# A change to a kernel

A Trainium2 kernel in Tile for eight cores. Each change is traced through the code before it is run; then its result is given, and at the end why.

## The inputs

From the reference program:

~~~python
D_MODEL = 1024
BATCH = 1
SEQ = 256
DEPTH = 4
CHUNK = 64
Q_BLOCK = 128
N_MIXERS = 3
RMS_EPS = 1e-6
NEG_INF = -1e30
SB_HEADS = 16
SB_HEAD_DIM = 64
MLA_HEADS = 16
MLA_NOPE = 64
MLA_ROPE = 32
MLA_V = 64
MLA_Q_RANK = 384
MLA_KV_RANK = 256
ROPE_THETA = 10000.0
SWA_Q_HEADS = 16
SWA_KV_HEADS = 4
SWA_HEAD_DIM = 64
SWA_WINDOW = 128
SWA_WINDOW_CHUNKS = SWA_WINDOW // CHUNK
SWA_KEYS = SWA_WINDOW_CHUNKS * CHUNK
REL_BUCKETS = 32
REL_MAX_DIST = 128
FFN_HIDDEN = -(-8 * D_MODEL // (3 * 256)) * 256
N_SB = (DEPTH + 2) // 3
N_MLA = (DEPTH + 1) // 3
N_SWA = DEPTH // 3
kernel_name = 'interleaved_stickbreak_mla_swa_sink_trunk'
_drawn_inputs = setup_float32
def setup_float32(seed: int = 0) -> dict:
    key = jax.random.key(0)
    ks = iter(jax.random.split(key, 32))
    def w(shape, fan_in):
        return jax.random.normal(next(ks), shape, jnp.float32) * fan_in ** -0.5
    def gain(shape):
        return 1.0 + 0.02 * jax.random.normal(next(ks), shape, jnp.float32)
    def small(shape, s=0.02):
        return s * jax.random.normal(next(ks), shape, jnp.float32)
    D = D_MODEL
    swa_qkv_w = (SWA_Q_HEADS + 2 * SWA_KV_HEADS) * SWA_HEAD_DIM
    return {
        'x': jax.random.normal(next(ks), (BATCH, SEQ, D), jnp.float32),
        'attn_norm': gain((DEPTH, D)),
        'ffn_norm': gain((DEPTH, D)),
        'final_norm': gain((D,)),
        'rel_bias': small((REL_BUCKETS, SWA_Q_HEADS), 0.5),
        'sb_w_qkv': w((N_SB, D, 3 * SB_HEADS * SB_HEAD_DIM), D),
        'sb_w_o': w((N_SB, SB_HEADS * SB_HEAD_DIM, D), SB_HEADS * SB_HEAD_DIM),
        'mla_w_down': w((N_MLA, D, MLA_Q_RANK + MLA_KV_RANK + MLA_ROPE), D),
        'mla_q_norm': gain((N_MLA, MLA_Q_RANK)),
        'mla_kv_norm': gain((N_MLA, MLA_KV_RANK)),
        'mla_w_uq': w((N_MLA, MLA_Q_RANK, MLA_HEADS * (MLA_NOPE + MLA_ROPE)), MLA_Q_RANK),
        'mla_w_ukv': w((N_MLA, MLA_KV_RANK, MLA_HEADS * (MLA_NOPE + MLA_V)), MLA_KV_RANK),
        'mla_w_o': w((N_MLA, MLA_HEADS * MLA_V, D), MLA_HEADS * MLA_V),
        'swa_w_qkv': w((N_SWA, D, swa_qkv_w), D),
        'swa_b_qkv': small((N_SWA, swa_qkv_w)),
        'swa_sinks': small((N_SWA, SWA_Q_HEADS), 0.5),
        'swa_w_o': w((N_SWA, SWA_Q_HEADS * SWA_HEAD_DIM, D), SWA_Q_HEADS * SWA_HEAD_DIM),
        'swa_b_o': small((N_SWA, D)),
        'ffn_w_gate': w((DEPTH, D, FFN_HIDDEN), D),
        'ffn_w_up': w((DEPTH, D, FFN_HIDDEN), D),
        'ffn_w_down': w((DEPTH, FFN_HIDDEN, D), FFN_HIDDEN),
    }
def setup_float32(seed=0):
    import zlib
    import numpy as np
    out = dict(_drawn_inputs(seed))
    spreads = {}
    factors = {'final_norm': 9.047,
     'mla_q_norm': 8.0,
     'mla_kv_norm': 8.0,
     'swa_b_qkv': 21.956,
     'swa_sinks': 64.0,
     'swa_b_o': 22.312,
     'rel_bias': 6.766}
    for name, (base, spread) in spreads.items():
        noise = np.random.default_rng([zlib.crc32(name.encode()), seed]).standard_normal(out[name].shape)
        drawn = base * np.exp(spread * noise) if base else spread * noise
        out[name] = __import__('jax').numpy.asarray(drawn.astype(out[name].dtype))
    for name, factor in factors.items():
        out[name] = (out[name] * factor).astype(out[name].dtype)
    return out
def setup_inputs():
    return {k: jnp.asarray(v).astype(jnp.bfloat16) for k, v in setup_float32(0).items()}
~~~

## The kernel

This version passes the check below. Parts that the changes do not touch are left out, as marked.

~~~python
import contextlib
import math
from collections import deque
import numpy as np
import ml_dtypes
import concourse.bass as bass
from concourse import mybir
BF = mybir.dt.bfloat16
F32 = mybir.dt.float32
HF = mybir.dt.float16
ACT = mybir.ActivationFunctionType
ALU = mybir.AluOpType
AX = mybir.AxisListType
ALL8 = ("core_a", "core_b", "hbm")
NEG = -1e30
GROUPS = [list(range(8))]
def input_shard_spec():
    return {
        "ffn_norm": (None, ALL8),
        "final_norm": (ALL8,),
        "rel_bias": (None, ALL8),
        "sb_w_o": (None, None, ALL8),
# ... lines 23 to 32 left out
def _t5_bucket(rel):
    nb, max_exact = 16, 8
    n = np.abs(rel)
    n_safe = np.maximum(n, 1).astype(np.float32)
    large = max_exact + (np.log(n_safe / max_exact) / math.log(128 / max_exact) * (nb - max_exact)).astype(np.int32)
    large = np.minimum(large, nb - 1)
    return np.where(rel > 0, nb, 0) + np.where(n < max_exact, n, large)
# ... lines 40 to 66 left out
def kernel(tc, ins, outs):
    nc = tc.nc
    with contextlib.ExitStack() as es:
        _Kernel(tc, ins, outs, es).build()
class _Event:
    time = None
class _Proc:
    def __init__(self, gen, clock):
        self.gen, self.clock, self.req, self.t = gen, clock, None, clock
class _Engine:
    def __init__(self, plan, eng, name):
        self.plan, self.eng, self.name = plan, eng, name
    def __getattr__(self, fn):
        call = getattr(self.eng, fn)
        def issue(*args, **kw):
            inst = call(*args, **kw)
            out = kw.get("out", args[0] if args else None)
            n = 1
            for d in list(out.shape)[1:]:
                n *= d
            if self.name == "PE":
                us = max(25, n * 0.53) / 1000
                if fn == "matmul" and args[1].dtype == F32:
                    us *= 4
            elif self.name == "DVE":
                us = (100 + n) / 960
            elif self.name == "ACT":
                us = (130 + n) / 1400
            else:
                us = 0.1
            self.plan.op(self.name, us, inst)
            return inst
        return issue
LAT = {"PE": 0.2, "DVE": 0.14, "ACT": 0.16, "POOL": 0.1, "SP": 0.1}
class _Kernel:
    def op(self, eng, us, inst):
        p = self.cur
        s = max(p.t + (LAT[p.eng] if p.eng not in (None, eng) else 0.0), self.free[eng])
        p.t = self.free[eng] = s + us
        p.eng = eng
        if eng in ("DVE", "ACT"):
            self.anchors.append((p.t, inst))
    def spawn(self, gen):
        p = _Proc(gen, self.cur.t + LAT[self.cur.eng] if self.cur is not None and self.cur.eng else 0.0)
        self.procs.append(p)
        self.step(p, p.clock)
    def step(self, p, now):
        prev, self.cur = getattr(self, "cur", None), p
        p.t, p.eng = now, None
        try:
            p.req = next(p.gen)
        except StopIteration:
            p.req = None
            self.procs.remove(p)
        if p.eng is not None:
            p.clock = max(p.t + LAT[p.eng], getattr(p, "arrive", 0.0))
        else:
            p.clock = max(p.clock, now)
        self.cur = prev
    def start_of(self, p):
        r = p.req
        if isinstance(r, _Event):
            return None if r.time is None else max(p.clock, r.time)
        if callable(r):
            return max(p.clock, r())
        return max(p.clock, self.free[r])
    def run(self):
        while self.procs:
            c = [(x, i) for i, x in enumerate(map(self.start_of, self.procs)) if x is not None]
            assert c, [p.req for p in self.procs]
            now, i = min(c)
            self.step(self.procs[i], now)
    def __init__(self, tc, ins, outs, es):
        self.tc, self.nc, self.ins, self.out = tc, tc.nc, ins, outs[0]
        nc = tc.nc
        self.free = {e: 0.0 for e in ("PE", "DVE", "ACT", "POOL", "SP", "DMA")}
        self.procs, self.anchors, self.cur = [], [], None
        self.vec, self.act = _Engine(self, nc.vector, "DVE"), _Engine(self, nc.scalar, "ACT")
        self.pe = _Engine(self, nc.tensor, "PE")
        self.mm = self.pe.matmul
        self.loaded = {}
        cb_np, cf_np = _constants()
        self.cb_d = nc.inline_tensor(cb_np, name="cb_const")
        self.cf_d = nc.inline_tensor(cf_np, name="cf_const")
        self.W = es.enter_context(tc.sbuf_pool(name="wts", bufs=1))
        self.C = es.enter_context(tc.sbuf_pool(name="cst", bufs=1))
        self.G = es.enter_context(tc.sbuf_pool(name="gat", bufs=1))
        self.S = es.enter_context(tc.sbuf_pool(name="act", bufs=2))
        self.S1 = es.enter_context(tc.sbuf_pool(name="act1", bufs=1))
        self.P = es.enter_context(tc.psum_pool(name="ps", bufs=4))
        self.D = es.enter_context(tc.tile_pool(name="dram", bufs=1, space=bass.MemoryType.DRAM))
        es.enter_context(tc.manual_schedule())
        self.es = es
        self.st = [dict(), dict()]
        self.queue = deque()
        self.w = {}
    def ld(self, tile_ap, src):
        return self.nc.sync.dma_start(out=tile_ap, in_=src)
    def add(self, us, name, fn):
        self.queue.append((us, name, fn))
    def load_ev(self, name):
        return self.loaded.setdefault(name, _Event())
    def loader(self):
        lead = 0.5
        while self.queue:
            yield lambda: max(self.free["DMA"] - lead, self.free["SP"])
            now = self.cur.t
            us, name, fn = self.queue.popleft()
            insts = fn()
            if not isinstance(insts, (list, tuple)):
                insts = [insts]
            after = None
            for t, inst in reversed(self.anchors[-400:]):
                if t <= now and (after is None or t > after[0]):
                    after = (t, inst)
            if after is not None:
                self.tc.add_manual_dep(
                    insts[0].ins, after[1].ins.name,
                    mybir.DependencyInfo(mybir.DependencyClass.Sync, mybir.DependencyReason.DATA), reason="paced load")
            self.cur.eng = "SP"
            self.free["SP"] = now + 0.1
            self.cur.t = now + 0.1
            self.free["DMA"] = max(now + 1.0, self.free["DMA"]) + us
            if not any(n == name for _, n, _ in self.queue):
                self.load_ev(name).time = self.free["DMA"] + 0.9
    def plan_loads(self):
        W, C, ins, w, ld, add = self.W, self.C, self.ins, self.w, self.ld, self.add
        pid, kv = self.pid, self.pid // 2
        def tile(name, pool, shape, dt=BF, tag=None):
            if name not in w:
                w[name] = pool.tile(shape, dt, name=tag or name)
            return w[name]
        def qkv(j):
            name = f"qkv{j}"
            for s in (1, 0, 2):
                add(1.5, name, lambda s=s: ld(tile(name, W, [128, 8, 384], tag="sbqkv")[:, :, s * 128:(s + 1) * 128],
                    ins["sb_w_qkv"][j, :, bass.ds(pid * 128 + s * 1024, 128)].rearrange("(k p) c -> p k c", p=128)))
        def wo(l, src):
            for h in range(2):
                add(0.73, f"wo{l}", lambda h=h: ld(tile(f"wo{l}", W, [128, 8, 128])[:, h * 4:h * 4 + 4, :],
                    src[h * 512:h * 512 + 512, :].rearrange("(k p) c -> p k c", p=128)))
        def gu(l):
            for hk in range(2):
                for nm in ("gate", "up"):
                    add(1.0, f"gu{l}", lambda hk=hk, nm=nm: ld(tile(f"{nm}{l}", W, [128, 8, 352], tag=f"{nm}{l % 3}")[:, hk * 4:hk * 4 + 4, :],
                        ins[f"ffn_w_{nm}"][l, hk * 512:hk * 512 + 512, :].rearrange("(k p) c -> p k c", p=128)))
        def dn(l):
            v = ins["ffn_w_down"][l]
            for u in range(2):
                add(0.73, f"dn{l}", lambda u=u: ld(tile(f"wd{l}", W, [128, 2, 1024], tag=f"wd{l % 3}")[:, u, :], v[u * 128:u * 128 + 128, :]))
            add(0.55, f"dn{l}", lambda: ld(tile(f"wt{l}", W, [96, 1024], tag=f"wt{l % 3}")[:], v[256:352, :]))
        def small(us, name, key, pool, shape, dt, sub, src):
            add(us, name, lambda: ld(sub(tile(key, pool, shape, dt)), src))
        qkv(0)
        small(0.36, "own", "xin", C, [128, 2, 128], BF, lambda a: a[:], ins["x"][0, :, bass.ds(pid * 128, 128)].rearrange("(a p) c -> p a c", p=128))
        G9 = [128, 9]
        small(0.22, "own", "gains", C, G9, BF, lambda a: a[:, 0:4], ins["attn_norm"][:, bass.ds(pid * 128, 128)].rearrange("l p -> p l"))
        small(0.22, "own", "gains", C, G9, BF, lambda a: a[:, 4:8], ins["ffn_norm"][:, :].rearrange("l p -> p l"))
        small(0.06, "own", "gains", C, G9, BF, lambda a: a[:, 8:9], ins["final_norm"][:].rearrange("(p o) -> p o", o=1))
        wo(0, ins["sb_w_o"][0])
        gu(0)
        dn(0)
        nb = self.cb_d.shape[1]
        small(0.7, "cst", "cb2", C, [128, nb - 512], BF, lambda a: a[:], self.cb_d[:, 512:nb])
        small(0.4, "mw", "wukv", W, [128, 2, 256], BF, lambda a: a[:], ins["mla_w_ukv"][0].rearrange("(k p) c -> p k c", p=128))
        for k in range(3):
            small(0.3, "mw", "wuq", W, [128, 3, 2, 128], BF, lambda a, k=k: a[:, k, :, 0:96],
                  ins["mla_w_uq"][0, k * 128:(k + 1) * 128, :].rearrange("p (h c) -> p h c", h=2))
        small(0.1, "mw", "mg", C, [128, 5], BF, lambda a: a[:, 0:3], ins["mla_q_norm"][0].rearrange("(k p) -> p k", p=128))
        small(0.1, "mw", "mg", C, [128, 5], BF, lambda a: a[:, 3:5], ins["mla_kv_norm"][0].rearrange("(k p) -> p k", p=128))
        small(0.75, "mw", "cf", C, [128, 512], F32, lambda a: a[:], self.cf_d[:, :])
        for hk in range(4):
            add(0.96, "wdn", lambda hk=hk: ld(tile("wdn", W, [128, 8, 672])[:, hk * 2:hk * 2 + 2, :],
                ins["mla_w_down"][0, hk * 256:hk * 256 + 256, :].rearrange("(k p) c -> p k c", p=128)))
        wo(1, ins["mla_w_o"][0])
        gu(1)
        dn(1)
        bqkv = ins["swa_b_qkv"]
        C3 = [128, 3]
        small(0.05, "sws", "bsw", C, C3, BF, lambda a: a[:, 0:1], bqkv[0, bass.ds(pid * 128, 128)].rearrange("(p o) -> p o", o=1))
        small(0.05, "sws", "bsw", C, C3, BF, lambda a: a[0:64, 1:2], bqkv[0, bass.ds(kv * 64 + 1024, 64)].rearrange("(p o) -> p o", o=1))
        small(0.05, "sws", "bsw", C, C3, BF, lambda a: a[64:128, 1:2], bqkv[0, bass.ds(kv * 64 + 1024, 64)].rearrange("(p o) -> p o", o=1))
        small(0.05, "sws", "bsw", C, C3, BF, lambda a: a[:, 2:3], ins["swa_b_o"][:, :].rearrange("o p -> p o"))
        small(0.05, "sws", "bv", C, [128, 64], BF, lambda a: a[:], bqkv[0, bass.ds(kv * 64 + 1280, 64)].partition_broadcast(128))
        small(0.05, "sws", "snk", C, [128, 2], BF, lambda a: a[:], ins["swa_sinks"][0].partition_broadcast(128))
        small(0.05, "sws", "relb", C, [32, 2], BF, lambda a: a[:], ins["rel_bias"][:, :])
        WS = [128, 8, 256]
        qs = ins["swa_w_qkv"]
        for c0, n, src, us in ((128, 64, kv * 64 + 1024, 0.73), (192, 64, kv * 64 + 1280, 0.73), (0, 128, pid * 128, 1.46)):
            small(us, "wsw", "wsw", W, WS, BF, lambda a, c0=c0, n=n: a[:, :, c0:c0 + n],
                  qs[0, :, bass.ds(src, n)].rearrange("(k p) c -> p k c", p=128))
        wo(2, ins["swa_w_o"][0])
        gu(2)
        dn(2)
        qkv(1)
        wo(3, ins["sb_w_o"][1])
        gu(3)
        small(0.1, "gfin", "gfin", C, [128, 128], BF, lambda a: a[:], ins["final_norm"][:].partition_broadcast(128))
        dn(3)
    def bcast(self, dst, src, pat="R p f -> S p R f", kind="repeat", us=0.75):
        s = next(self.semi)
        inc = self.cc.remote_dma_broadcast_einops(dst[:], src, remote_sem=s, **{kind: pat})
        self.cc.wait_inc(s, inc, acquire=[dst[:]])
        self.op("POOL", 0.1, None)
        p = self.cur
        self.free["DMA"] = max(p.t + 0.4, self.free["DMA"]) + us
        p.arrive = self.free["DMA"] + 0.3
    def ps(self, t):
        return self.P.tile([128, 512], F32, name=f"ps{t}")
    def stats(self, k, t, src, ev, gcol):
        S, s = self.S, self.st[t]
        xr = S.tile([128, 128], F32, name=f"xr{t}")
        yield "DVE"
        self.vec.tensor_tensor(out=xr[:], in0=src, in1=s["x"][:], op=ALU.add)
        s["x"] = xr
        yield "ACT"
        sq = S.tile([128, 128], BF, name=f"sq{t}")
        self.act.activation(sq[:], xr[:], ACT.Square)
        yield "PE"
        pt = self.ps(t)
        self.mm(pt[0:1, 0:128], self.onec[:, 0:1], sq[:], start=True, stop=True)
        yield "DVE"
        row = S.tile([1, 128], F32, name=f"row{t}")
        self.vec.tensor_copy(row[:], pt[0:1, 0:128])
        yield "POOL"
        self.bcast(self.RW[k][t], row[:], "R p f -> S (R p) f", us=0.02)
        if gcol is not None:
            self.spawn(self.gained(t, gcol))
        yield "PE"
        pt = self.ps(t)
        rw = self.RW[k][t]
        self.mm(pt[:, 0:128], self.ones8[:, 0:128], rw[:], start=True, stop=True)
        self.mm(pt[:, 128:129], rw[:], self.ones8[:, 0:1], start=True, stop=True)
        yield "ACT"
        ln = S.tile([128, 129], F32, name=f"ln{t}")
        self.act.activation(ln[:], pt[:, 0:129], ACT.Ln, scale=1.0 / 1024, bias=self.eps[:])
        r = S.tile([128, 129], F32, name=f"r{k}{t}")
        self.act.activation(r[:], ln[:], ACT.Exp, scale=-0.5)
        s["r"] = r
        self.done(ev)
    def gained(self, t, col):
        yield "DVE"
        xg = self.S.tile([128, 128], F32, name=f"xgr{t}")
        self.vec.tensor_scalar(xg[:], self.st[t]["x"][:], col, None, op0=ALU.mult)
        self.st[t]["xg"] = xg
    def done(self, ev):
        ev.time = self.cur.t + LAT[self.cur.eng]
    def gain(self, l, k):
        return self.gf[:, k * 4 + l:k * 4 + l + 1]
    def start(self):
        nc, C, ins = self.nc, self.C, self.ins
        nc.scalar.preload_act_table_set("natural_log_exp_and_others")
        cb = C.tile([128, 512], BF, name="cb")
        self.ld(cb[:, 0:128], self.cb_d[:, 0:128])
        xn = [C.tile([128, 1024], BF, name=f"xn{t}") for t in range(2)]
        for t in range(2):
            self.ld(xn[t][:], ins["x"][0, t * 128:t * 128 + 128, :])
        g0 = C.tile([128, 8], BF, name="g0")
        nc.scalar.dma_start(out=g0[:], in_=ins["attn_norm"][0].rearrange("(k p) -> p k", p=128))
        nc.scalar.dma_start(out=cb[:, 128:512], in_=self.cb_d[:, 128:512])
        pid = nc.sync.partition_id()
        self.pid = pid
        self.ident, self.sbmask, self.tri, self.full8 = [cb[:, i * 128:(i + 1) * 128] for i in range(4)]
        self.free["DMA"] = 4.0
        self.free["ACT"] = 1.4
        self.free["SP"] = 1.5
        self.plan_loads()
        self.ones8 = C.tile([8, 129], F32, name="ones8")
        onef = C.tile([128, 128], F32, name="onef")
        self.onec = C.tile([128, 128], BF, name="onec")
        self.eps = C.tile([128, 1], F32, name="eps")
        for tl, val in ((self.eps, 1e-6), (onef, 1.0), (self.ones8, 1.0), (self.onec, 1.0)):
            nc.vector.memset(tl[:], val)
        G = self.G
        self.XG = [[G.tile([128, 8, 128], HF, name=f"xg{k}{t}") for t in range(2)] for k in range(2)]
        self.RW = [[G.tile([8, 128], F32, name=f"rw{k}{t}") for t in range(2)] for k in range(2)]
        self.OG = [G.tile([128, 8, 128], HF, name=f"og{t}") for t in range(2)]
        self.DG = [G.tile([128, 8, 128], HF, name=f"dg{t}") for t in range(2)]
        self.FG = [G.tile([128, 8, 65], F32, name=f"fg{t}") for t in range(2)]
        self.X0 = [C.tile([128, 8, 128], HF, name=f"x0{t}") for t in range(2)]
        self.Qz = [C.tile([128, 2, 128], HF, name=f"qz{t}") for t in range(2)]
        self.Vz = [[C.tile([128, 384], HF, name=f"vz{k}{t}") for t in range(2)] for k in range(2)]
        self.KR = [C.tile([128, 128], F32, name=f"kr{t}") for t in range(2)]
        for t in range(2):
            nc.gpsimd.memset(self.Qz[t][:], 0.0)
            nc.gpsimd.memset(self.KR[t][:], 1.0)
            for k in range(2):
                nc.gpsimd.memset(self.Vz[k][t][:], 0.0)
        shared = [a[:] for k in self.XG for a in k] + [a[:] for k in self.RW for a in k] + [a[:] for a in self.OG]
        shared += [a[:] for a in self.DG] + [a[:] for a in self.FG]
        self.cc = self.es.enter_context(self.tc.collective(replica_groups=GROUPS, shared_outs=shared, sems=60))
        self.semi = iter(self.cc.sems)
        self.identh = C.tile([128, 128], HF, name="identh")
        self.identf = C.tile([128, 128], F32, name="identf")
        self.g0f = C.tile([128, 8], F32, name="g0f")
        self.gf = C.tile([128, 9], F32, name="gf")
        self.xn, self.onef, self.g0 = xn, onef, g0
        self.rev = [[[_Event(), _Event()] for t in range(2)] for l in range(4)]
        self.kvev = [[_Event(), _Event()] for l in range(4)]
        self.ownev = [_Event(), _Event()]
        self.prepev = [_Event() for _ in range(4)]
        nc.vector.tensor_copy(self.identf[:], self.ident)
    def init_x(self, t):
        S, xn = self.S, self.xn
        self.cur.clock = 3.5 + t
        self.spawn(self.init_r(t))
        yield "PE"
        pt = self.P.tile([128, 8, 128], BF, name=f"ps{t}")
        for k in range(8):
            self.pe.transpose(pt[:, k, :], xn[t][:, k * 128:(k + 1) * 128], self.ident)
        if t == 0:
            yield "DVE"
            self.vec.tensor_copy(self.g0f[:], self.g0[:])
        yield "DVE"
        x0 = self.X0[t]
        for a, b in ((0, 3), (3, 5)):
            self.vec.tensor_tensor(out=x0[:, a:b, :], in0=pt[:, a:b, :],
                                   in1=self.g0f[:, a:b].unsqueeze(2).to_broadcast([128, b - a, 128]), op=ALU.mult)
        self.cur.t -= 0.7
        for k in range(5, 8):
            self.act.activation(x0[:, k, :], pt[:, k, :], ACT.Copy, scale=self.g0f[:, k:k + 1])
    def init_r(self, t):
        S, C = self.S, self.C
        self.cur.clock = 3.2 + t
        yield "ACT"
        junk = self.S1.tile([128, 1024], BF, name="junk")
        ssq = C.tile([128, 1], F32, name=f"ssq{t}")
        self.act.activation(junk[:], self.xn[t][:], ACT.Square, accum_out=ssq[:])
        yield "ACT"
        ln = C.tile([128, 1], F32, name=f"ln0{t}")
        self.act.activation(ln[:], ssq[:], ACT.Ln, scale=1.0 / 1024, bias=self.eps[:])
        r = self.S.tile([128, 129], F32, name=f"r0{t}")
        self.act.activation(r[:, 128:129], ln[:], ACT.Exp, scale=-0.5)
        yield "DVE"
        dg = C.tile([128, 128], F32, name=f"dg0{t}")
        self.vec.tensor_scalar(dg[:], self.identf[:], r[:, 128:129], None, op0=ALU.mult)
        yield "PE"
        pr = self.ps(t)
        self.mm(pr[:, 0:128], self.onef[:], dg[:], start=True, stop=True)
        yield "ACT"
        self.act.copy(r[:, 0:128], pr[:, 0:128])
        self.st[t]["r"] = r
        self.done(self.rev[0][0][t])
    def own_x(self):
        yield self.load_ev("own")
        yield "DVE"
        self.vec.tensor_copy(self.gf[:], self.w["gains"][:])
        self.vec.tensor_copy(self.identh[:], self.ident)
        for t in range(2):
            yield "PE"
            px = self.P.tile([128, 128], BF, name=f"ps{t}")
            self.pe.transpose(px[:], self.w["xin"][:, t, :], self.ident)
            yield "ACT"
            xr = self.S.tile([128, 128], F32, name=f"xr{t}")
            self.act.copy(xr[:], px[:])
            self.st[t]["x"] = xr
            yield from self.gained(t, self.gain(0, 1))
            self.done(self.ownev[t])
    def acc(self, out, w, x, start=True, stop=True):
        for r in range(8):
            self.mm(out, w(r), x(r), start=(start and r == 0), stop=(stop and r == 7), skip_group_check=True)
    def vout(self, vz):
        return vz[:].rearrange("p (h c) -> p h c", h=2)[:, :, 0:64]
    def send_o(self, t, po):
        yield "ACT"
        om = self.S.tile([128, 128], HF, name=f"om{t}")
        self.act.copy(om[:], po[:, 0:128])
        yield "POOL"
        self.bcast(self.OG[t], om[:])
    def softmax_av(self, t, pl, n, vts, sink):
        S, mm, vec, act = self.S1, self.mm, self.vec, self.act
        nk = n // 128
        yield "DVE"
        nm = S.tile([128, 2], F32, name=f"nm{t}")
        vec.tensor_reduce(nm[:], pl, AX.X, ALU.max, negate=True)
        self.free["DVE"] += n * 2 / 960
        self.cur.t = self.free["DVE"]
        if sink is not None:
            vec.tensor_tensor(out=nm[:], in0=nm[:], in1=sink[:], op=ALU.min)
        yield "ACT"
        sm = S.tile([128, 2], F32, name=f"sm{t}")
        p = S.tile([128, 2, 256], HF, name=f"p{t}")
        for h in range(2):
            act.activation(p[:, h, 0:n], pl[:, h, :], ACT.Exp, bias=nm[:, h:h + 1], accum_out=sm[:, h:h + 1])
        if sink is not None:
            d = S.tile([128, 2], F32, name=f"sd{t}")
            vec.tensor_tensor(out=d[:], in0=nm[:], in1=sink[:], op=ALU.subtract)
            self.cur.eng = "ACT"
            se = S.tile([128, 2], F32, name=f"se{t}")
            act.activation(se[:], d[:], ACT.Exp)
        yield "DVE"
        if sink is not None:
            vec.tensor_tensor(out=sm[:], in0=sm[:], in1=se[:], op=ALU.add)
        ri = S.tile([128, 2], F32, name=f"ri{t}")
        vec.reciprocal(ri[:], sm[:])
        pn = S.tile([128, 2, 256], HF, name=f"pn{t}")
# ... lines 463 to 465 left out
        pt = self.P.tile([128, 2, 2, 128], HF, name=f"ps{t}")
        pT = S.tile([128, 2, 2, 128], HF, name=f"pT{t}")
        for h in range(2):
            for kt in range(nk):
                self.pe.transpose(pt[:, h, kt, :], pn[:, h, kt * 128:(kt + 1) * 128], self.identh[:])
        yield "DVE"
        vec.tensor_copy(pT[:, 0, 0:nk, :], pt[:, 0, 0:nk, :])
        self.cur.t -= 0.3
        act.copy(pT[:, 1, 0:nk, :], pt[:, 1, 0:nk, :])
        yield "PE"
        po = self.ps(t)
        for h in range(2):
            for kt in range(nk):
                mm(po[:, 0:128], vts[kt][:, h * 128:(h + 1) * 128], pT[:, h, kt, :],
                   start=(h == 0 and kt == 0), stop=(h == 1 and kt == nk - 1))
        yield from self.send_o(t, po)
    def sb(self, l, t):
        S, mm, vec, act = self.S1, self.mm, self.vec, self.act
        yield self.load_ev(f"qkv{l // 3}")
        w = self.w[f"qkv{l // 3}"]
        x = self.X0[t] if l == 0 else self.XG[0][t]
        yield "PE"
        pq = self.ps(t)
# ... lines 489 to 495 left out
        kT = S.tile([128, 128], HF, name=f"kT{t}")
        self.kts[t] = kT
        Qz = self.Qz[t]
        vec.tensor_tensor(out=kT[:], in0=pq[:, 128:256], in1=ra[:, 0:128], op=ALU.mult)
        vec.tensor_tensor(out=Qz[0:64, 0, :], in0=pq[0:64, 0:128], in1=ra[0:64, 0:128], op=ALU.mult)
        vec.tensor_tensor(out=Qz[64:128, 1, :], in0=pq[64:128, 0:128], in1=ra[64:128, 0:128], op=ALU.mult)
        vz = self.Vz[l // 3]
        vev = _Event()
        self.spawn(self.sb_v(l, t, x, w, ra, vz[t], vev))
        q2 = Qz[:].rearrange("p h q -> p (h q)")
        zs, sps, evs = [None, None], [None, None], [None, None]
        def zpart(kt, ev):
            diag = kt == t
            yield "PE"
            z = self.ps(t)
            zs[kt] = z
            mm(z[:, 0:256], self.kts[kt][:], q2, start=True, stop=not diag)
            if diag:
                mm(z[:, 0:256].rearrange("p (h q) -> p h q", h=2), self.ident,
                   self.sbmask.unsqueeze(1).to_broadcast([128, 2, 128]), start=False, stop=True)
            yield "DVE"
            vec.tensor_scalar(z[:, 0:256], z[:, 0:256], 320.0, None, op0=ALU.min)
            yield "ACT"
            e = S.tile([128, 256], F32, name=f"e{t}")
            act.activation(e[:], z[:, 0:256], ACT.Exp, scale=0.125)
            yield "ACT"
            sp = S.tile([128, 256], HF, name=f"sp{t}{kt}")
            act.activation(sp[:], e[:], ACT.Ln, bias=1.0)
            sps[kt] = sp
            self.done(ev)
        if t == 1:
            yield self.kvev[l][0]
        for kt in range(t, -1, -1):
            evs[kt] = _Event()
            self.spawn(zpart(kt, evs[kt]))
        att = [None, None]
        po = None
        for kt in range(t, -1, -1):
            yield evs[kt]
            yield "PE"
            z = zs[kt]
            mm(z[:, 0:256], self.tri, sps[kt][:], start=False, stop=(kt == t), skip_group_check=True)
            if kt != t:
                mm(z[:, 0:256], self.full8, sps[t][:], start=False, stop=True, skip_group_check=True)
            yield "ACT"
            a = S.tile([128, 2, 128], HF, name=f"att{t}{kt}")
            att[kt] = a
            act.activation(a[:].rearrange("p h q -> p (h q)"), z[:, 0:256], ACT.Exp, scale=0.125)
        yield vev
        yield "PE"
        po = self.ps(t)
        for kt in range(t, -1, -1):
            for h in range(2):
                mm(po[:, 0:128], vz[kt][:, h * 128:(h + 1) * 128], att[kt][:, h, :],
                   start=(kt == t and h == 0), stop=(kt == 0 and h == 1))
        yield from self.send_o(t, po)
    def sb_v(self, l, t, x, w, ra, vz, ev):
        yield "PE"
        pv = self.ps(t)
        self.acc(pv[:, 0:128], lambda r: x[:, r, :], lambda r: w[:, r, 256:384])
        yield "ACT"
        self.act.activation(self.vout(vz), pv[:, 0:128].rearrange("p (h c) -> p h c", h=2), ACT.Copy, scale=ra[:, 128:129])
        self.done(ev)
        self.done(self.kvev[l][t])
    def mla_prep(self):
        w, vec = self.w, self.vec
        for n in ("cst", "mw"):
            yield self.load_ev(n)
        cb2 = w["cb2"]
        self.mlam, self.swam_a, self.swam_b, self.sel, self.onehot = [
            cb2[:, a:a + n] for a, n in ((0, 64), (64, 128), (192, 256), (448, 64), (512, 384))]
        yield "DVE"
        self.mgf = self.C.tile([128, 5], F32, name="mgf")
        vec.tensor_copy(self.mgf[:], w["mg"][:])
        wuq = w["wuq"]
        vec.tensor_scalar(wuq[:, :, :, 96:112], wuq[:, :, :, 80:96], -1.0, None, op0=ALU.mult)
        vec.tensor_copy(wuq[:, :, :, 112:128], wuq[:, :, :, 64:80])
        yield self.load_ev("wdn")
        wdn = w["wdn"]
        wrp = self.W.tile([128, 8, 64], BF, name="wrp")
        yield "DVE"
        vec.tensor_copy(wrp[:, :, 0:32], wdn[:, :, 640:672])
        yield "DVE"
        vec.tensor_scalar(wrp[:, :, 32:48], wdn[:, :, 656:672], -1.0, None, op0=ALU.mult)
        vec.tensor_copy(wrp[:, :, 48:64], wdn[:, :, 640:656])
        self.wrp = wrp
        self.mkT = [None, None]
        self.done(self.prepev[1])
    def mla(self, l, t):
        S, mm, w, vec, act = self.S1, self.mm, self.w, self.vec, self.act
        yield self.prepev[1]
        x = self.XG[0][t]
        wdn, wuq, wukv, cf = w["wdn"], w["wuq"], w["wukv"], w["cf"]
        d = S.tile([128, 5, 128], HF, name=f"md{t}")
        sq = S.tile([128, 5, 128], BF, name=f"msq{t}")
        ms = S.tile([128, 257], F32, name=f"ms{t}")
        ln = S.tile([128, 257], F32, name=f"mln{t}")
# ... lines 593 to 595 left out
        def latent(m):
            pd = self.ps(t)
            self.acc(pd[:, 0:128], lambda r: wdn[:, r, m * 128:(m + 1) * 128], lambda r: x[:, r, :])
            self.spawn(latent2(m, pd))
        def latent2(m, pd):
            yield "ACT"
            act.activation(sq[:, m, :], pd[:, 0:128], ACT.Square)
            yield rev
            yield "DVE"
            vec.scalar_tensor_tensor(d[:, m, :], pd[:, 0:128], self.mgf[:, m:m + 1], self.st[t]["r"][:, 0:128], op0=ALU.mult, op1=ALU.mult)
            self.done(evs[m])
# ... lines 607 to 613 left out
        r2 = S.tile([128, 129], F32, name=f"r2{t}")
        vec.tensor_tensor(out=r2[:], in0=ra[:], in1=ra[:], op=ALU.mult)
        kr = S.tile([128, 128], HF, name=f"krope{t}")
        kev, kvn, kdone = _Event(), _Event(), _Event()
        KR = self.KR[t]
        rc = S.tile([128, 1], F32, name=f"mrc{t}")
        def rope():
            yield "PE"
            pr = self.ps(t)
            self.acc(pr[64:128, 0:128], lambda r: self.wrp[:, r, :], lambda r: x[:, r, :])
            yield "DVE"
            csr = S.tile([128, 128], F32, name=f"csr{t}")
            vec.tensor_tensor(out=csr[64:128, :], in0=cf[64:128, 256 + t * 128:256 + t * 128 + 128], in1=ra[64:128, 0:128], op=ALU.mult)
            yield "DVE"
            vec.tensor_tensor(out=kr[64:128, :], in0=pr[64:128, 0:128], in1=csr[64:128, :], op=ALU.mult)
            self.done(kev)
# ... lines 630 to 645 left out
        def kpart():
# ... lines 647 to 658 left out
            kT = S.tile([128, 2, 128], HF, name=f"mk{t}")
# ... lines 660 to 686 left out
        vec.tensor_tensor(out=ms[:, 129:257], in0=pq[:, 256:384], in1=r2[:, 0:128], op=ALU.mult)
# ... lines 688 to 690 left out
        rq = S.tile([128, 128], F32, name=f"mrq{t}")
        act.activation(rq[:], ln[:, 129:257], ACT.Exp, scale=-0.5)
        yield "DVE"
        csq = S.tile([128, 128], F32, name=f"csq{t}")
        vec.tensor_tensor(out=csq[:], in0=cf[:, t * 128:t * 128 + 128], in1=rq[:], op=ALU.mult)
        q = S.tile([128, 2, 128], HF, name=f"mq{t}")
        vec.tensor_tensor(out=q[:], in0=pq[:, 0:256].rearrange("p (h c) -> p h c", h=2),
                          in1=csq[:].unsqueeze(1).to_broadcast([128, 2, 128]), op=ALU.mult)
# ... lines 699 to 710 left out
    def swa_prep(self):
        nc, w, C, mm, vec = self.nc, self.w, self.C, self.mm, self.vec
        yield self.load_ev("sws")
        yield self.prepev[1]
        yield "DVE"
        bsw = w["bsw"]
        bq = C.tile([128, 3], F32, name="bq")
        vec.tensor_copy(bq[:, 1:3], bsw[:, 1:3])
        vec.tensor_scalar(bq[:, 0:1], bsw[:, 0:1], 0.125, None, op0=ALU.mult)
        nsk = C.tile([128, 2], F32, name="nsk")
        vec.tensor_scalar(nsk[:], w["snk"][:], -1.0, None, op0=ALU.mult)
        tb = C.tile([128, 2, 384], BF, name="tb")
        scr = [self.D.tile([128, 384], BF, name=f"scr{h}") for h in range(2)]
        ba = C.tile([128, 2, 128], BF, name="ba")
        bb = C.tile([128, 2, 256], BF, name="bb")
        for h in range(2):
            yield "PE"
            pb = self.ps(h)
            mm(pb[:, 0:384], w["relb"][:, h:h + 1].to_broadcast([32, 128]), self.onehot[0:32, :], start=True, stop=True)
            yield "DVE"
            vec.tensor_copy(tb[:, h, :], pb[:, 0:384])
        for h in range(2):
            yield "SP"
            nc.sync.dma_start(out=scr[h][:, :], in_=tb[:, h, :])
            self.op("SP", 0.1, None)
        self.cur.arrive = self.cur.t + 3.0
        for h in range(2):
            flat = scr[h][:, :].rearrange("a b -> (a b)")
            def skew(c, n):
                v = flat[c:c + 127 * 383 + n]
                return bass.AP(v.tensor, v.offset, [[383, 128], [1, n]])
            yield "SP"
            nc.sync.dma_start(out=ba[:, h, :], in_=skew(255, 128))
            nc.sync.dma_start(out=bb[:, h, :], in_=skew(127, 256))
            self.op("SP", 0.2, None)
        self.cur.arrive = self.cur.t + 3.0
        for h in range(2):
            yield "DVE"
            vec.tensor_tensor(out=ba[:, h, :], in0=ba[:, h, :], in1=self.swam_a, op=ALU.add)
            yield "DVE"
            vec.tensor_tensor(out=bb[:, h, :], in0=bb[:, h, :], in1=self.swam_b, op=ALU.add)
        self.bq, self.nsk, self.bias = bq, nsk, [ba, bb]
        self.skT = [None, None]
        self.done(self.prepev[2])
    def swa(self, l, t):
        S, mm, vec = self.S1, self.mm, self.vec
# ... lines 757 to 769 left out
        def vpart():
            yield "PE"
            pv = self.ps(t)
            self.acc(pv[:, 0:64], lambda r: x[:, r, :], lambda r: w[:, r, 192:256])
            yield "DVE"
            for h in range(2):
                vec.scalar_tensor_tensor(vz[:, h * 192:h * 192 + 64], pv[:, 0:64], ra[:, 128:129], self.w["bv"][:], op0=ALU.mult, op1=ALU.add)
            self.done(vev)
            self.done(self.kvev[l][t])
        yield "DVE"
        qk = S.tile([128, 2, 128], F32, name=f"sqk{t}")
        vec.tensor_tensor(out=qk[:], in0=pq[:, 0:256].rearrange("p (h c) -> p h c", h=2),
                          in1=ra[:, 0:128].unsqueeze(1).to_broadcast([128, 2, 128]), op=ALU.mult)
        kT = S.tile([128, 128], HF, name=f"skT{t}")
# ... lines 784 to 801 left out
    def oproj(self, l, t):
        S, vec = self.S, self.vec
# ... lines 804 to 806 left out
        pt = self.ps(t)
# ... lines 808 to 812 left out
        msg = S.tile([128, 128], HF, name=f"msg{t}")
        src = pt[:, 0:128]
        if l == 2:
            yb = self.S1.tile([128, 128], F32, name=f"yb{t}")
# ... lines 817 to 822 left out
    def last_xt(self, t):
        yield self.rev[3][1][t]
        yield "PE"
        px = self.ps(t)
        self.pe.transpose(px[:, 0:128], self.st[t]["x"][:], self.identf[:])
        yield "ACT"
        xt = self.S.tile([128, 128], F32, name=f"xt{t}")
        self.act.copy(xt[:], px[:, 0:128])
        self.st[t]["xt"] = xt
    def ffn(self, l, t):
        S, mm, w, vec, act = self.S1, self.mm, self.w, self.vec, self.act
# ... lines 834 to 839 left out
        def hidden(pt, K, nu, ev, hd):
            yield rev
            ra = self.st[t]["r"]
            N = nu * 128
            rb = ra[0:K, 0:128].unsqueeze(1).to_broadcast([K, nu, 128])
            def v(a):
                return a.rearrange("p (u c) -> p u c", u=nu)
            f = {n: S.tile([128, N], F32, name=f"{n}{t}{nu}") for n in ("gp", "ge", "gr")}
            yield "DVE"
            vec.tensor_tensor(out=v(f["gp"][0:K]), in0=v(pt[0:K, 0:N]), in1=rb, op=ALU.mult)
            vec.tensor_scalar(f["ge"][0:K], f["gp"][0:K], -41.0, None, op0=ALU.max)
            def up():
                yield "DVE"
                vec.tensor_tensor(out=v(f["gr"][0:K]), in0=v(f["gp"][0:K]), in1=rb, op=ALU.mult)
                yield "DVE"
                vec.tensor_tensor(out=f["gr"][0:K], in0=pt[0:K, N:2 * N], in1=f["gr"][0:K], op=ALU.mult)
                self.done(uev)
# ... lines 857 to 869 left out
        for j, (cols, K, nu) in enumerate(((0, 128, 2), (256, 96, 1))):
            pt = self.ps(t)
            h = S.tile([128, nu * 128], HF, name=f"hd{t}{nu}")
# ... lines 873 to 880 left out
        wd, wt = w[f"wd{l}"], w[f"wt{l}"]
        pd = [self.ps(t) for _ in range(2)]
        last = l == 3
        dm = S.tile([128, 8, 128], HF, name=f"dm{t}")
        dv = dm[:].rearrange("p s f -> p (s f)")
        for u in range(3):
            K = 128 if u < 2 else 96
# ... lines 888 to 890 left out
            for b in range(2):
                yield "PE"
                if last:
                    mm(pd[b][:], hh, ww[:, b * 512:(b + 1) * 512], start=(u == 0), stop=(u == 2))
                else:
                    for j in range(4):
                        c = (b * 4 + j) * 128
                        mm(pd[b][:, j * 128:(j + 1) * 128], ww[:, c:c + 128], hh, start=(u == 0 and j == 0), stop=(u == 2),
                           skip_group_check=True)
                if u == 2 and b == 0:
                    aev = _Event()
                    def evac():
                        yield "ACT"
                        act.copy(dv[:, 0:512], pd[0][:])
                        self.done(aev)
                    self.spawn(evac())
        yield "DVE"
        vec.tensor_copy(dv[:, 512:1024], pd[1][:])
# ... lines 909 to 911 left out
        yield "PE"
        pt = self.ps(t)
        s = self.st[t]
        dg = self.DG[t]
        self.acc(pt[:, 0:128], lambda r: self.identh[:], lambda r: dg[:, r, :])
        if not last:
            yield "DVE"
            msg = self.S.tile([128, 128], HF, name=f"msg{t}")
            vec.scalar_tensor_tensor(msg[:], pt[:, 0:128], self.gain(l + 1, 0), s["xg"][:], op0=ALU.mult, op1=ALU.add)
            self.spawn(self.stats(0, t, pt[:, 0:128], self.rev[l + 1][0][t], self.gain(l + 1, 1)))
            yield "POOL"
            self.bcast(self.XG[0][t], msg[:])
# ... lines 924 to 926 left out
        FG = self.FG[t]
        xf = S.tile([128, 128], F32, name=f"xf{t}")
        vec.tensor_tensor(out=xf[:], in0=pt[:, 0:128], in1=s["xt"][:], op=ALU.add)
        msg = S.tile([128, 65], F32, name=f"fm{t}")
        junk = S.tile([128, 128], F32, name=f"jk{t}")
        vec.tensor_tensor(out=msg[:, 0:64].bitcast(BF), in0=xf[:], in1=w["gfin"][:], op=ALU.mult)
        self.cur.t -= 0.24
        act.activation(junk[:], xf[:], ACT.Square, accum_out=msg[:, 64:65])
        yield "POOL"
        self.bcast(FG, msg[:])
        yield "DVE"
        ssum = S.tile([128, 1], F32, name=f"fs{t}")
        vec.tensor_reduce(ssum[:], FG[:, :, 64], AX.X, ALU.add)
        yield "ACT"
        ln = S.tile([128, 1], F32, name=f"fl{t}")
        act.activation(ln[:], ssum[:], ACT.Ln, scale=1.0 / 1024, bias=self.eps[:])
        rf = S.tile([128, 1], F32, name=f"fr{t}")
        act.activation(rf[:], ln[:], ACT.Exp, scale=-0.5)
        res = S.tile([128, 8, 128], BF, name=f"res{t}")
        yield "DVE"
        for hh, fn in ((0, vec), (1, act)):
            src = FG[:, hh * 4:hh * 4 + 4, 0:64].bitcast(BF)
            if hh == 0:
                vec.tensor_scalar(res[:, 0:4, :], src, rf[:], None, op0=ALU.mult)
            else:
                act.activation(res[:, 4:8, :], src, ACT.Copy, scale=rf[:])
            self.nc.sync.dma_start(out=self.out[0, t * 128:(t + 1) * 128, hh * 512:hh * 512 + 512],
                                   in_=res[:, hh * 4:hh * 4 + 4, :].rearrange("p a b -> p (a b)"))
    def half(self, t):
        yield from self.init_x(t)
        attn = [self.sb, self.mla, self.swa, self.sb]
        for l in range(4):
            yield from attn[l](l, t)
            yield from self.oproj(l, t)
            yield from self.ffn(l, t)
    def build(self):
        self.start()
        for g in (self.half(0), self.half(1), self.own_x(), self.mla_prep(), self.swa_prep(), self.loader()):
            self.spawn(g)
        self.run()
        assert not self.queue
~~~

## The check

Each version is built for the chip and then run in the instruction-level simulator with its race detector on. The run must end, and the outputs must be finite and agree with the reference within bounds. A version can fail by a data race, a semaphore race, a deadlock, NaN or inf, wrong values, a read of memory that it has not written, or a refusal by the build. The simulator fills memory that was never written with NaN and refuses most reads of bytes that still belong to an earlier tile. Tile gives a tile its slot at its first write; tiles of one tag take their slots in the order in which the code first writes them, while other ready work may be reordered; a deadlock over slots is found when the kernel is built.

## Change 1, to the kernel above

~~~diff
--- before.py
+++ after.py
@@ -71,8 +71,8 @@
 class _Event:
     time = None
 class _Proc:
-    def __init__(self, gen, clock):
-        self.gen, self.clock, self.req, self.t = gen, clock, None, clock
+    def __init__(self, gen, clock, late):
+        self.gen, self.clock, self.req, self.t, self.late = gen, clock, None, clock, late
 class _Engine:
     def __init__(self, plan, eng, name):
         self.plan, self.eng, self.name = plan, eng, name
@@ -106,8 +106,9 @@
         p.eng = eng
         if eng in ("DVE", "ACT"):
             self.anchors.append((p.t, inst))
-    def spawn(self, gen):
-        p = _Proc(gen, self.cur.t + LAT[self.cur.eng] if self.cur is not None and self.cur.eng else 0.0)
+    def spawn(self, gen, late=None):
+        c = self.cur
+        p = _Proc(gen, 0.0 if c is None else c.t + LAT[c.eng] if c.eng else c.t, c.late if late is None else late)
         self.procs.append(p)
         self.step(p, p.clock)
     def step(self, p, now):
@@ -119,7 +120,8 @@
             p.req = None
             self.procs.remove(p)
         if p.eng is not None:
-            p.clock = max(p.t + LAT[p.eng], getattr(p, "arrive", 0.0))
+            lat = 0.0 if p.req == p.eng == "PE" else LAT[p.eng]
+            p.clock = max(p.t + lat, getattr(p, "arrive", 0.0))
         else:
             p.clock = max(p.clock, now)
         self.cur = prev
@@ -132,9 +134,9 @@
         return max(p.clock, self.free[r])
     def run(self):
         while self.procs:
-            c = [(x, i) for i, x in enumerate(map(self.start_of, self.procs)) if x is not None]
+            c = [(x + p.late, i, x) for i, p in enumerate(self.procs) if (x := self.start_of(p)) is not None]
             assert c, [p.req for p in self.procs]
-            now, i = min(c)
+            _, i, now = min(c)
             self.step(self.procs[i], now)
     def __init__(self, tc, ins, outs, es):
         self.tc, self.nc, self.ins, self.out = tc, tc.nc, ins, outs[0]
@@ -167,9 +169,11 @@
     def load_ev(self, name):
         return self.loaded.setdefault(name, _Event())
     def loader(self):
-        lead = 0.5
+        lead = 0.7
         while self.queue:
-            yield lambda: max(self.free["DMA"] - lead, self.free["SP"])
+            first = self.queue[0][1] in ("qkv0", "own", "wo0", "gu0")
+            if not first:
+                yield lambda: max(self.free["DMA"] - lead, self.free["SP"])
             now = self.cur.t
             us, name, fn = self.queue.popleft()
             insts = fn()
@@ -179,7 +183,7 @@
             for t, inst in reversed(self.anchors[-400:]):
                 if t <= now and (after is None or t > after[0]):
                     after = (t, inst)
-            if after is not None:
+            if after is not None and not first:
                 self.tc.add_manual_dep(
                     insts[0].ins, after[1].ins.name,
                     mybir.DependencyInfo(mybir.DependencyClass.Sync, mybir.DependencyReason.DATA), reason="paced load")
@@ -199,21 +203,24 @@
         def qkv(j):
             name = f"qkv{j}"
             for s in (1, 0, 2):
-                add(1.5, name, lambda s=s: ld(tile(name, W, [128, 8, 384], tag="sbqkv")[:, :, s * 128:(s + 1) * 128],
-                    ins["sb_w_qkv"][j, :, bass.ds(pid * 128 + s * 1024, 128)].rearrange("(k p) c -> p k c", p=128)))
+                for h in range(2):
+                    add(0.75, name, lambda s=s, h=h: ld(tile(name, W, [128, 8, 384], tag="sbqkv")[:, h * 4:h * 4 + 4, s * 128:(s + 1) * 128],
+                        ins["sb_w_qkv"][j, h * 512:h * 512 + 512, bass.ds(pid * 128 + s * 1024, 128)].rearrange("(k p) c -> p k c", p=128)))
         def wo(l, src):
             for h in range(2):
                 add(0.73, f"wo{l}", lambda h=h: ld(tile(f"wo{l}", W, [128, 8, 128])[:, h * 4:h * 4 + 4, :],
                     src[h * 512:h * 512 + 512, :].rearrange("(k p) c -> p k c", p=128)))
         def gu(l):
-            for hk in range(2):
-                for nm in ("gate", "up"):
-                    add(1.0, f"gu{l}", lambda hk=hk, nm=nm: ld(tile(f"{nm}{l}", W, [128, 8, 352], tag=f"{nm}{l % 3}")[:, hk * 4:hk * 4 + 4, :],
-                        ins[f"ffn_w_{nm}"][l, hk * 512:hk * 512 + 512, :].rearrange("(k p) c -> p k c", p=128)))
+            for nm in ("gate", "up"):
+                for hk in range(4):
+                    add(0.53, f"gu{l}", lambda hk=hk, nm=nm: ld(tile(f"{nm}{l}", W, [128, 8, 352], tag=f"{nm}{l % 3}")[:, hk * 2:hk * 2 + 2, :],
+                        ins[f"ffn_w_{nm}"][l, hk * 256:hk * 256 + 256, :].rearrange("(k p) c -> p k c", p=128)))
         def dn(l):
             v = ins["ffn_w_down"][l]
             for u in range(2):
-                add(0.73, f"dn{l}", lambda u=u: ld(tile(f"wd{l}", W, [128, 2, 1024], tag=f"wd{l % 3}")[:, u, :], v[u * 128:u * 128 + 128, :]))
+                for c in (0, 512):
+                    add(0.39, f"dn{l}", lambda u=u, c=c: ld(tile(f"wd{l}", W, [128, 2, 1024], tag=f"wd{l % 3}")[:, u, c:c + 512],
+                        v[u * 128:u * 128 + 128, c:c + 512]))
             add(0.55, f"dn{l}", lambda: ld(tile(f"wt{l}", W, [96, 1024], tag=f"wt{l % 3}")[:], v[256:352, :]))
         def small(us, name, key, pool, shape, dt, sub, src):
             add(us, name, lambda: ld(sub(tile(key, pool, shape, dt)), src))
@@ -235,9 +242,8 @@
         small(0.1, "mw", "mg", C, [128, 5], BF, lambda a: a[:, 0:3], ins["mla_q_norm"][0].rearrange("(k p) -> p k", p=128))
         small(0.1, "mw", "mg", C, [128, 5], BF, lambda a: a[:, 3:5], ins["mla_kv_norm"][0].rearrange("(k p) -> p k", p=128))
         small(0.75, "mw", "cf", C, [128, 512], F32, lambda a: a[:], self.cf_d[:, :])
-        for hk in range(4):
-            add(0.96, "wdn", lambda hk=hk: ld(tile("wdn", W, [128, 8, 672])[:, hk * 2:hk * 2 + 2, :],
-                ins["mla_w_down"][0, hk * 256:hk * 256 + 256, :].rearrange("(k p) c -> p k c", p=128)))
+        for k in range(8):
+            add(0.5, "wdn", lambda k=k: ld(tile("wdn", W, [128, 8, 672])[:, k, :], ins["mla_w_down"][0, k * 128:k * 128 + 128, :]))
         wo(1, ins["mla_w_o"][0])
         gu(1)
         dn(1)
@@ -286,8 +292,9 @@
         pt = self.ps(t)
         self.mm(pt[0:1, 0:128], self.onec[:, 0:1], sq[:], start=True, stop=True)
         yield "DVE"
-        row = S.tile([1, 128], F32, name=f"row{t}")
-        self.vec.tensor_copy(row[:], pt[0:1, 0:128])
+        row = S.tile([1, 256], BF, name=f"row{t}")
+        self.vec.tensor_copy(row[:, 0:128], pt[0:1, 0:128])
+        self.vec.tensor_tensor(out=row[:, 128:256], in0=pt[0:1, 0:128], in1=row[:, 0:128], op=ALU.subtract)
         yield "POOL"
         self.bcast(self.RW[k][t], row[:], "R p f -> S (R p) f", us=0.02)
         if gcol is not None:
@@ -295,13 +302,18 @@
         yield "PE"
         pt = self.ps(t)
         rw = self.RW[k][t]
-        self.mm(pt[:, 0:128], self.ones8[:, 0:128], rw[:], start=True, stop=True)
-        self.mm(pt[:, 128:129], rw[:], self.ones8[:, 0:1], start=True, stop=True)
+        nr = 129 if k == 0 else 128
+        for hl in range(2):
+            self.mm(pt[:, 0:128], self.ones8[:, 0:128], rw[:, hl * 128:hl * 128 + 128], start=(hl == 0), stop=(hl == 1))
+        if k == 0:
+            for hl in range(2):
+                self.mm(pt[:, 128:129], rw[:, hl * 128:hl * 128 + 128], self.ones8[:, 0:1], start=(hl == 0), stop=(hl == 1))
         yield "ACT"
         ln = S.tile([128, 129], F32, name=f"ln{t}")
-        self.act.activation(ln[:], pt[:, 0:129], ACT.Ln, scale=1.0 / 1024, bias=self.eps[:])
+        self.act.activation(ln[:, 0:nr], pt[:, 0:nr], ACT.Ln, scale=1.0 / 1024, bias=self.eps[:])
+        yield "ACT"
         r = S.tile([128, 129], F32, name=f"r{k}{t}")
-        self.act.activation(r[:], ln[:], ACT.Exp, scale=-0.5)
+        self.act.activation(r[:, 0:nr], ln[:, 0:nr], ACT.Exp, scale=-0.5)
         s["r"] = r
         self.done(ev)
     def gained(self, t, col):
@@ -331,7 +343,7 @@
         self.free["ACT"] = 1.4
         self.free["SP"] = 1.5
         self.plan_loads()
-        self.ones8 = C.tile([8, 129], F32, name="ones8")
+        self.ones8 = C.tile([8, 129], BF, name="ones8")
         onef = C.tile([128, 128], F32, name="onef")
         self.onec = C.tile([128, 128], BF, name="onec")
         self.eps = C.tile([128, 1], F32, name="eps")
@@ -339,7 +351,7 @@
             nc.vector.memset(tl[:], val)
         G = self.G
         self.XG = [[G.tile([128, 8, 128], HF, name=f"xg{k}{t}") for t in range(2)] for k in range(2)]
-        self.RW = [[G.tile([8, 128], F32, name=f"rw{k}{t}") for t in range(2)] for k in range(2)]
+        self.RW = [[G.tile([8, 256], BF, name=f"rw{k}{t}") for t in range(2)] for k in range(2)]
         self.OG = [G.tile([128, 8, 128], HF, name=f"og{t}") for t in range(2)]
         self.DG = [G.tile([128, 8, 128], HF, name=f"dg{t}") for t in range(2)]
         self.FG = [G.tile([128, 8, 65], F32, name=f"fg{t}") for t in range(2)]
@@ -368,7 +380,7 @@
         nc.vector.tensor_copy(self.identf[:], self.ident)
     def init_x(self, t):
         S, xn = self.S, self.xn
-        self.cur.clock = 3.5 + t
+        self.cur.clock = 3.9 + 1.5 * t
         self.spawn(self.init_r(t))
         yield "PE"
         pt = self.P.tile([128, 8, 128], BF, name=f"ps{t}")
@@ -387,7 +399,7 @@
             self.act.activation(x0[:, k, :], pt[:, k, :], ACT.Copy, scale=self.g0f[:, k:k + 1])
     def init_r(self, t):
         S, C = self.S, self.C
-        self.cur.clock = 3.2 + t
+        self.cur.clock = 3.8 + 1.5 * t
         yield "ACT"
         junk = self.S1.tile([128, 1024], BF, name="junk")
         ssq = C.tile([128, 1], F32, name=f"ssq{t}")
@@ -961,7 +973,8 @@
             yield from self.ffn(l, t)
     def build(self):
         self.start()
-        for g in (self.half(0), self.half(1), self.own_x(), self.mla_prep(), self.swa_prep(), self.loader()):
-            self.spawn(g)
+        for g, late in ((self.half(0), 0.0), (self.half(1), 0.25), (self.own_x(), 0.3), (self.mla_prep(), 0.4),
+                        (self.swa_prep(), 0.4), (self.loader(), 0.0)):
+            self.spawn(g, late)
         self.run()
         assert not self.queue
~~~

### Trace

1. The diff in order.
   - `_Proc`, `spawn`, `step`, `run`: a `late` bias for choosing which process is emitted next. A child's clock is `c.t` where it was 0.0, and PE to PE carries no latency.
   - `loader`: lead 0.7; items named qkv0, own, wo0, gu0 go out at once without a manual dependency.
   - Loads of sbqkv, gate/up, wd and wdn are cut into smaller slices of the same tiles.
   - `stats`: `row` becomes [1,256] BF (high and low parts), `RW` [8,256] BF, `ones8` BF [8,129]. Two accumulating matmuls per output; column 128 is written only for `k == 0`; there is one extra `yield "ACT"`.
   - `init_x`, `init_r`: later start clocks. `build`: passes `late`.

2. Emission helpers. Does `spawn` fail when `cur` is None? The nested conditional gives 0.0, and `build` always passes `late`, so `c.late` is not evaluated. Inside a generator `c` exists and `c.late` is inherited. `LAT` holds PE, DVE, ACT, POOL and SP, every value `eng` takes. In `run` the tuple `(x + p.late, i, x)` has a unique `i`, and `now` is the unbiased `x`. If `p.req` is a lambda, the chained comparison is false, which is harmless.

3. Loader, first trips. It is spawned last, at `cur.t` 0.0. The queue holds six qkv0, five own (xin and four... the code lists xin plus three gains items).
   Correction: own has four items. Then come two wo0 and eight gu0, so 20 DMAs go out with `now` running 0.0 to 1.9, and dn0 is the first to yield. Those first writes land in fresh slots, so the omitted dependency protected nothing; it was only pacing. Each event time is still set when the last item of its name leaves the queue. No later item bears one of those four names.

4. Slices.
   - qkv: h=0 covers rows 0:512 into k 0:4, h=1 rows 512:1024 into k 4:8. Columns s*128 match for s = 1, 0, 2.
   - gu: hk=0 gives rows 0:256 into k 0:2; hk=3 gives rows 768:1024 into k 6:8.
   - wd: u in 0,1 and c in 0,512 covers [128,2,1024].
   - wdn: k=7 is rows 896:1024, [128,672] on both sides.

   Every byte read before is still written, and Tile orders readers after these DMAs.

5. Shared weight slots. sbqkv is reused by qkv1 and gate0/up0/wd0/wt0 by layer 3. Summing the planned times before qkv1 gives about 43 µs: 4.0, then 4.5, 1.02, 1.46, 4.24, 2.11, 0.7, 2.25, 4.0, 7.81, 0.35, 2.92, 7.81. The former sizes differ by well under 1 µs. The layer 0 projections run far earlier in the plan, so their reads are emitted before the slot changes tile.

6. `row`. The first `tensor_copy` writes columns 0:128 in BF; the subtraction reads `pt[0:1, 0:128]` from PSUM and those columns, and writes 128:256. One PSUM input is within VectorE's limit, and both inputs are on partition 0. The Trainium skill's VectorE page warns that a same-engine read-after-write needs a semaphore; Tile tracks that dependency by the tile's access history. In bytes, 256 BF is 512, as 128 F32 was, in `row` and per `RW` row. The einops pattern gives R=8, p=1, f=256, matching the new destination. High plus low keeps about 16 bits or more, so the sum of squares is accurate enough.

7. The matmuls. `ones8[:,0:128]` is [8,128] and `rw[:, 0:128]` is [8,128], both BF with K=8. For hl=0 start is true, for hl=1 stop is true. Then the column group starts in the same bank. Does its start destroy columns 0:128? The skill's PSUM page states that such a start clears bits over the bank, not data, and the first group has already finished; nothing accumulates there afterwards. The column group is [8,128] against [8,1], M=128, N=1, accumulated twice. Correct.

8. Column 128 for `k == 1` is never written. Who reads it? `ln[:, 0:nr]` and `r[:, 0:nr]` stay within bounds. `hidden` reads `ra[0:K, 0:128]`. `sb_v` and `vpart` read `ra[:, 128:129]`, and mla's `r2` reads all 129 columns; these are attention stages, fed by `stats(0, ...)` or by `init_r`, which writes both parts. The next attention's r replaces `s["r"]` before its event is done. `last_xt` does not touch r. Other lines of `ffn` are left out; the printed arithmetic with r is feature-major and needs only 0:128.

9. Reuse of `RW` by remote writers. The next write to `RW[0][t]` comes a layer later, after the writing core has received every peer's OG and DG of that layer. Each core sends those only after its r, hence after all two or four matmuls that read `rw`, since Ln depends on them. The added reads are inside that chain. The broadcast count is unchanged, so the semaphores are consumed as before, and emission is the same on all cores.

10. PSUM slots under changed order. Tags ps0 and ps1 have four banks each. The danger is mla: `latent2` waits for `rev`, and `stats` needs one more `ps(t)` to produce it. If four latent tiles were first-written ahead of that one, a cycle would arise. Latents now chain without the 0.2 gap, about 0.54 µs each, so the fourth would start about 1.6 µs after XG arrives. RW follows XG by about 0.9 µs when the DMA clock is idle, including the extra DVE op. That places `stats`' tile after about two latents. Load pacing could widen the gap, and the lines that say how many latents precede `rev` are left out. This stays an open risk, not a shown fault. Children inherit `late`, so within one half the order is not biased.

11. Start clocks. `g0f` is written by half 0 at about 4.6 and read by half 1 after 5.4, so its write is emitted first. `junk` is one slot used in turn. The new yield between Ln and Exp only admits other ACT work; `ln` has two slots per half and one stats runs at a time for each half.

12. Forecast: no printed line shows a failure. The riskiest new access is the 128-column r of `k == 1`, closed by `rb = ra[0:K, 0:128]`; the residual worry is a PSUM slot cycle in mla from changed emission order. A pass is the likelier outcome.

Verdict before the run: it passes the check (chance of passing: 77 in 100).

### Result

The version deadlocked.

~~~text
concourse.bass_interp.DeadlockException: Deadlock detected!
Tile e1_2262 (needed by I-2263, InstActivation from kernel.py::82) is waiting for a slot of tag 'e1' (without tag= or offset=, a tile's tag is its name) of pool 'act1' (bufs=1); all of that tag's slots are held by e1_2260.
If the tiles on a line above must be live at the same time, raise bufs= for their tag or give some of them another tag.
Core 0, ins I-2265, InstActivation from kernel.py::82 deadlocked waiting for instruction I-2263, InstActivation from kernel.py::82 to start in instruction I-2265
Core 0, ins I-2267, InstActivation from kernel.py::82 deadlocked waiting for instruction I-2263, InstActivation from kernel.py::82 to complete in instruction I-2267
Core 0, ins I-2272, InstMatmult from kernel.py::82 deadlocked waiting for instruction I-2265, I
~~~

## Trying a fix

The message names tag `e1` of pool `act1`: I-2263 needs `e1_2262` while `e1_2260` holds the only slot. In `sb` with t=1, two `zpart` processes, kt 1 and 0, share `e{t}` and yield between Exp and Ln. Their mins take (100+256)/960 = 0.371 back to back. If the first ends at D, its Exp ends at D+0.416 and its Ln is ready at D+0.576; the second Exp is ready at D+0.511 and goes first. I-2263 is then that Exp, and the reader that frees the slot, likely I-2265, stands behind it on ACT. The message is cut after that. What set it off is likely `spawn`'s `c.t` in place of 0.0, which can put both scores behind `sb_v`, adjacent. A repair must emit Exp and Ln together; dropping the yield needs no extra slot. The new yield in `stats` splits `ln{t}`, but that has two slots.

~~~diff
--- before.py
+++ after.py
@@ -531,5 +531,4 @@
             e = S.tile([128, 256], F32, name=f"e{t}")
             act.activation(e[:], z[:, 0:256], ACT.Exp, scale=0.125)
-            yield "ACT"
             sp = S.tile([128, 256], HF, name=f"sp{t}{kt}")
             act.activation(sp[:], e[:], ACT.Ln, bias=1.0)
~~~

With no yield between them, the writer and the only reader of each `e1` tile are neighbours in ACT order, whatever the planned clocks say, so this cycle cannot form. No space or semaphore count changes. The plan's later order can shift slightly, since Ln now starts without the 0.16 latency. The remaining risk is a second slot cycle that this one hid, above all over the four `ps` banks in `mla`; it is judged smaller than the chance of passing. Chance of passing: 80 in 100.

The patched version passed the check.

The run confirms that emitting Exp and Ln together removes the slot cycle, and that the feared PSUM cycle in `mla` does not stop this order; the version was not run on a chip. It cures the fault for the check. It gives up planning other ACT work between the two calls. It does not prove that `c.t` set the fault off, nor that I-2265 is the first Ln; both stay likely only. The text before the run was too strict in saying that a repair must emit Exp and Ln together: as the message says, more `bufs=` or another tag, such as one per `kt` as `sp{t}{kt}` has, would also give the second tile a slot.

## Why change 1 failed

The deciding rule, of which the message shows the first half: a tile cannot be first written while all slots of its tag are held, and a slot comes free after the held tile's last use, here its last reader. The fixed ACT order likely comes from `manual_schedule`. Before the change the same yield stood in `zpart`; only the planned order, each Ln before the next Exp, can have protected the single slot. Which of the planner edits swapped the pair is not pinned.

On a chip. The build stops while the instructions are being ordered, so no program exists and nothing reaches a chip.

The trace in hindsight. No step visited `zpart`. Step 10 looked for slot cycles only in PSUM, and step 11 weighed only two SBUF tags, `junk` and `ln`, leaving the other single-slot tags of pool `act1` unexamined. Step 12 is wrong to say that no printed line shows a failure and to leave a PSUM cycle in mla as the only residual worry: the lines in `zpart` that put a yield between the write and the read of a single-slot tile are printed.

The printed durations expose the hazard: with back-to-back DVE work and ACT free, the second Exp is ready 0.065 µs before the first Ln. Other work can reverse that.

Step 5 is also loose: the own loads sum to 0.86, not 1.02, and the recut sizes differ by 3 × (0.24 + 0.10) + 0.16 = 1.18 µs, not under 1. Step 10's mla risk is not addressed by the repair, and the patched version passed.

To carry over. When a change alters the order in which concurrent generators emit work, check every tag of which the live generators can hold more tiles than it has slots, with a yield between write and last read. A write that waits for a slot must not stand, in its engine's order, ahead of the last read that frees the slot or of work that this read depends on. A write on another engine, when the read needs neither it nor anything behind it, merely waits.
